# A change to a kernel

A Trainium2 kernel in raw Bass. Each change is traced through the code before it is run; then its result is given, and at the end why.

## The inputs

From the reference program:

~~~python
D_MODEL = 2048
BATCH = 1
SEQ = 256
DEPTH = 1
HEAD_DIM = 128
N_HEADS_TOTAL = D_MODEL // HEAD_DIM
N_HEADS_A = N_HEADS_TOTAL // 2
N_HEADS_B = N_HEADS_TOTAL - N_HEADS_A
DIFF_QK_DIM = HEAD_DIM // 2
WIDTH_A = N_HEADS_A * HEAD_DIM
WIDTH_B = N_HEADS_B * HEAD_DIM
MIX_WIDTH = WIDTH_A + WIDTH_B
IN_PROJ_WIDTH = 3 * WIDTH_A + 3 * WIDTH_B
DILATED_PATTERNS = ((128, 1), (512, 4), (2048, 16))
D_FF = -(-8 * D_MODEL // (3 * 256)) * 256
ROPE_THETA = 10000.0
RMS_EPS = 1e-6
Q_BLOCK = 128
MLSTM_HEADS = 8
MLSTM_QK_DIM = 128
MLSTM_V_DIM = 256
MLSTM_QK_WIDTH = MLSTM_HEADS * MLSTM_QK_DIM
MLSTM_V_WIDTH = MLSTM_HEADS * MLSTM_V_DIM
CHUNK = 64
CONV_WIDTH = D_MODEL
CONV_GROUPS = 16
CONV_K = 3
EPS = 1e-6
SPLIT_WIDTHS = (
    MLSTM_QK_WIDTH, MLSTM_QK_WIDTH,
    MLSTM_V_WIDTH, MLSTM_V_WIDTH, MLSTM_V_WIDTH,
    MLSTM_HEADS, MLSTM_HEADS,
    CONV_WIDTH, CONV_WIDTH, CONV_WIDTH, CONV_WIDTH,
    D_MODEL, D_MODEL,
)
IN_WIDTH = sum(SPLIT_WIDTHS)
def setup_inputs(seed=0):
    out = dict(first_inputs(seed))
    for name, value in second_inputs(seed + 1).items():
        if name != "x":
            out[name + "_2"] = value
    return out
def setup_inputs(seed=0):
    import zlib
    import numpy as np
    out = dict(_drawn_inputs(seed))
    spreads = {}
    factors = {'g_pre_attn': 3.55,
     'g_out_a': 4.558,
     'lambda_q1': 4.378,
     'lambda_k1': 8.0,
     'lambda_q2': 200.0,
     'g_subln_b': 6.363,
     'g_post_attn': 3.449,
     'g_pre_ffn': 2.77,
     'g_post_ffn': 3.972,
     'norm1_w_2': 6.491,
     'b_ada_2': 5.319,
     'headnorm_w_2': 200.0,
     'lambda_k2': 3.005}
    for name, (base, spread) in spreads.items():
        noise = np.random.default_rng([zlib.crc32(name.encode()), seed]).standard_normal(out[name].shape)
        drawn = base * np.exp(spread * noise) if base else spread * noise
        out[name] = __import__('jax').numpy.asarray(drawn.astype(out[name].dtype))
    for name, factor in factors.items():
        out[name] = (out[name] * factor).astype(out[name].dtype)
    return out
~~~

## The kernel

This version passes the check below. Parts that the changes do not touch are left out, as marked.

~~~python
import math
from collections import namedtuple
from contextlib import ExitStack
import numpy as np
import concourse.bass as bass
from concourse import mybir
F32 = mybir.dt.float32
F32R = mybir.dt.float32r
I32 = mybir.dt.int32
ALU = mybir.AluOpType
ACT = mybir.ActivationFunctionType
AX = mybir.AxisListType
RADD = bass.bass_isa.ReduceOp.add
P = 128
D = 2048
S = 256
NT = S // P
NK = D // P
HD = 128
NH = 8
QKD = 64
MIXW = NH * HD
# ... lines 23 to 28 left out
GAB_AT = 16400
LAMBDA_INIT = 0.8 - 0.6 * math.exp(0.0)
EPS = 1e-6
BIG = 1e30
SQUARES_BOUND = 3.4028235e38 / 256
RAWS = 4
HLS = 4
OUT_BOUND = 1.9e19
ADA_CHUNKS, ADA_OF_C, ADA_FIRST = 144, 96, 32
GATE_AT = (32, 80, 128)
MOD_AT = (48, 96)
TWO_PI_1 = 6.28125
TWO_PI_2 = float(np.float32(np.floor((2 * math.pi - TWO_PI_1) * 2 ** 21) / 2 ** 21))
TWO_PI_3 = float(np.float32(2 * math.pi - TWO_PI_1 - TWO_PI_2))
ROUND = 1.5 * 2 ** 23
Q_K, V_AT, CONV, O_AT, Z_AT, GATE_B, GATE_A, PROJ_B, PROJ_A, OUT_2 = 0, 4, 8, 24, 28, 32, 36, 40, 44, 48
GROUPS_2 = 52
HALVES_2 = 8 * GROUPS_2
EVAC = 11
SWITCHES = {PROJ_B: 0, PROJ_A: 1, OUT_2: 2}
W_IN_COLS = [3072, 4096, 3584, 4608, 5120, 5632, 0, 1024, 512, 1536, 2048, 2560]
QK_GROUPS = [0, 1, 2, 3, 6, 7, 8, 9]
V_GROUPS = [4, 5, 10, 11]
W_OUT_CHUNKS = [(0, 2), (0, 3), (1, 2), (1, 3), (2, 2), (2, 3), (1, 0), (1, 1), (2, 0), (2, 1), (0, 0), (0, 1),
                (3, 0), (3, 1), (3, 2), (3, 3)]
EARLY = 4
DIRECT = (0, 1, 2, 3)
DIRECT_PAIRS = 6
ADA_BEHIND = list(range(20, 64))
ADA_ORDER = [*range(62), *range(64, 78), 62, 63, 78, 79, *range(80, 144)]
ADA_WITH_FFN = 76
UNITS_AT = 40
def first_half(h):
    if h < 8 * EARLY:
        n, g = divmod(h, EARLY)
    else:
        g, n = divmod(h, 8)
    return g, n, n == 0, n == 7
def first_bank(g):
    return 2 * g if g < EARLY else 2 * (g % 2)
def is_direct(h):
    if h >= 8 * EARLY:
        return False
    g, n, *_ = first_half(h)
    return g in DIRECT and n < DIRECT_PAIRS
def qk_turn_bank(i, t):
# ... lines 75 to 86 stand in the diff
def unit_at(h, off):
    n, r = divmod(h - UNITS_AT - off, 4)
    return n if r == 0 and 0 <= n < NH else None
def dilated_at(h, off):
    for i in range(NH):
        if h - off == (74 + 2 * i if i < 4 else 76 + 2 * i):
# ... lines 93 to 100 stand in the diff
    if g < O_AT:
        j, t = divmod(g - CONV, 4)
        return "w_in_2", CONV_AT + 2048 * (2, 0, 3, 1)[t] + 512 * j
    if g < Z_AT:
        return "w_in_2", 4096 + 512 * (g - O_AT)
    if g < GATE_B:
        return "w_in_2", 6144 + 512 * (g - Z_AT)
    if g < GATE_A:
        return "w_in_2", GAB_AT + 2048 + 512 * (g - GATE_B)
    if g < PROJ_B:
        return "w_in_2", GAB_AT + 512 * (g - GATE_A)
    return ("w_proj_b_2", "w_proj_a_2", "w_out_2")[(g - PROJ_B) // 4], 512 * (g % 4)
def left_at(h):
    g, n = divmod(h - EVAC, 8)
    return g if n == 0 and 0 <= g < GROUPS_2 else None
def head_at(h, off):
    n, r = divmod(h - 44 - off, 12)
    return n if r == 0 and 0 <= n < MH else None
def conv_at(h, off):
    j, r = divmod(h - off - (8 * (CONV + 3) + EVAC), 32)
    return 4 * j + r // 2 if 0 <= j < 4 and r % 2 == 0 and r < 8 else None
def conv_turn_at(h):
    j, r = divmod(h - 1 - (8 * (CONV + 3) + EVAC), 32)
    return (j, r) if 0 <= j < 4 and r < 16 else None
SPLIT = (1, 2)
TURNS = [[(n, (u,)) for u in range(NT) for n in range(first)] + [(n, (0, 1)) for n in range(first, 8)] for first in SPLIT]
PARTS_BEFORE = 14
PARTS_SWITCH = PARTS_BEFORE + sum(len(order) for order in TURNS)
ROOT_OUT, ROOT_ROWS, ROOT_LAST = ((2, 4), (6, 8)), ((3, 5), (7, 9)), (10, 11)
def turn_no(t, n, u):
    order = TURNS[t]
    return len(TURNS[0]) * t + 1 + next(i for i, (m, us) in enumerate(order) if m == n and u in us)
def positions_of(us):
    return slice(us[0] * P, (us[-1] + 1) * P)
BLOCKS = [(a, b) for a in range(4) for b in range(4)]
def quarter_at(h, first, off):
    n, r = divmod(h - off - 8 * first, 8)
    return n if r == 0 and 0 <= n < 4 else None
class Section:
    def __init__(self, plan, name, body, n_iter, groups=0):
        self.name, self.body, self.n_iter, self.groups = name, body, n_iter, groups
        self.leads_direct = name in ("ffn", "second")
        self.n_chunks = len(body)
        self.n_halves = 2 * sum(kind == "W" for kind, *_ in body)
        self.n_ada = sum(kind == "A" for kind, *_ in body)
        assert self.n_chunks % RAWS == 0 and self.n_halves % HLS == 0
# ... lines 147 to 149 left out
        for j, (kind, *what) in enumerate(body):
# ... lines 151 to 160 left out
        self.before = list(plan.last)
# ... lines 162 to 175 left out
    def half(self, i, off):
        return self.half0 + i * self.n_halves + off
    def ada_chunk(self, i, off=0):
        return self.ada0 + i * self.n_ada + off
    def group(self, i, off=0):
        return self.group0 + i * self.groups + off
# ... lines 182 to 235 left out
def turned_at(h):
    g, part = divmod(h - 22, 16)
    return (g, part) if 0 <= g < 11 else None
def build(nc, x, c_rows, pos_cols, smalls, lambda_q1, lambda_k1, lambda_q2, lambda_k2,
# ... lines 240 to 243 left out
    with ctx:
# ... lines 245 to 249 left out
        PS = ctx.enter_context(nc.psum_tensor("PS", [P, 8, 512], F32))
# ... lines 251 to 261 left out
        MIXC = sb("MIXC", [P, 2])
# ... lines 263 to 265 left out
        SMALL = sb("SMALL", [P, 224])
        WIFH = sb("WIFH", [P, NK, 16], F32R)
        WIFL = sb("WIFL", [P, NK, 16], F32R)
        READ = sb("READ", [P, 8 * EARLY])
# ... lines 270 to 284 left out
        RA0 = lambda i: SMALL[:, 16 + 2 * i:18 + 2 * i]
# ... lines 286 to 288 left out
        def region(at, *shape):
            n = int(np.prod(shape))
            assert at + n <= RF, (at, shape)
            v = R[:, at:at + n]
# ... lines 293 to 305 left out
        VO = region(0, NT, 2048)
# ... lines 307 to 310 left out
        QT = [region(at + 1024 * n, 4, S) for at in (8192, 4096) for n in range(4)]
        PART = region(4096, NT, 512)
        MTB = region(8192, NH, S)
# ... lines 314 to 319 left out
        PT = region(16384, 8, 384)
# ... lines 321 to 324 left out
        OCB = region(20608, 2, HD)
        ONES_SQUARE = region(20608, P)
        C_IN = region(13312, 2048)[0:1, :]
        OCA = [region(14336 + 256 * n, NT, HD) for n in range(4)]
# ... lines 329 to 358 left out
        names = """small_in c_in x_in x_in_1 ms_0 root_0 rstd_0 xn_0 mixc_ready c_silu c_spread cact_ready attn_in pos_in mask_in cs_done angles_done lam_ready
# ... lines 360 to 362 left out
            qk_t qt_ready s_done neg_ready exp_done t_ready attn_ready r_ready pt_t pt_ready pv_done o_done oc_ready ssq_done
# ... lines 364 to 391 left out
        def as_it_is(h):
            n, g = divmod(h, EARLY)
            return WHOLE[:, (n * len(DIRECT) + DIRECT.index(g)) % 4, :]
# ... lines 395 to 408 left out
        def _(sp):
# ... lines 410 to 444 left out
            for it in sec.items:
                g, k = it["what"]
                _, at = source_of(g)
                if k == 0 and g < PROJ_B:
                    if g >= 4:
                        sp.wait_ge(s.group_out, left(g - 4))
                    sp.dma_start(BIAS4[:, g % 4, :], b_in_2[0:1, at:at + 512].to_broadcast([P, 512]))\
# ... lines 452 to 454 left out
            for n, (u, cols) in enumerate(((0, slice(0, 1024)), (0, slice(1024, 2048)), (1, slice(0, 512)), (1, slice(512, 1280)))):
# ... lines 456 to 459 left out
        def _(pool):
# ... lines 461 to 467 left out
            for n, v in enumerate((lambda_q1, lambda_k1, lambda_q2, lambda_k2)):
# ... lines 469 to 471 left out
            pool.wait_ge(s.s_done, NH)
# ... lines 473 to 491 left out
        def _(act):
            link = chain(act, s.act_chain)
            def hi_half(sec, i, it, hf):
# ... lines 495 to 498 left out
                if is_direct(h):
                    wait(act, s.half_used, h + 1 - 4 * EARLY // len(DIRECT))
                    act.activation(as_it_is(h), whole, ACT.Copy).then_inc(s.hi_ready, 1)
                    return
                wait(act, s.half_used, h + 1 - HLS)
                act.activation(HI[:, (it["half"] + hf) % HLS, :], whole, ACT.Copy).then_inc(s.hi_ready, steps(sec, it, hf))
# ... lines 505 to 510 left out
            def down_halves():
                sec = secs["down"]
                for it in sec.items:
# ... lines 514 to 518 left out
                    act.activation(XH[:, k % 4, :], FT[:, k, :], ACT.Copy).then_inc(s.xs_hi, 1)
# ... lines 520 to 539 left out
            def modulate_rows(t, n, us):
# ... lines 541 to 547 left out
                for kk in range(2):
                    k = 2 * n + kk
                    m = act.activation(modulated(n, us)[:, kk, :], turned_to(t, n, us)[:, kk, :], ACT.Identity,
                                       bias=MOD[:, MOD_AT[t] + k:MOD_AT[t] + k + 1], scale=SCALE[:, k:k + 1])
                m.then_inc(s.pair_out, 1)
            def turned_high(t, n, us):
                act.wait_ge(s.pair_out, turn_no(t, n, us[0]))
                act.activation(XH[:, 2 * n:2 * n + 2, positions_of(us)], modulated(n, us), ACT.Copy).then_inc(s.xh_ready, 1)
# ... lines 556 to 569 left out
            for n in range(2):
                act.wait_ge(s.c_spread, n + 1)
                m = act.activation(C_ROW[:, 1024 * n:1024 * n + 1024], PS[:, 2 * n:2 * n + 2, :].rearrange("p b n -> p (b n)"), ACT.Copy)
# ... lines 573 to 582 left out
            act.activation(XN[:, 1, :], X[:, 1, :], ACT.Copy, scale=RSTD[:, 1:2]).then_inc(s.rows_normed, 1)
            for b in range(4):
                act.wait_ge(s.src_t, b + 1)
                act.activation(XT[:, 4 * b:4 * b + 4, :], PS[:, 2 * b:2 * b + 2, :].rearrange("p b (k t) -> p (b k) t", t=S),
                               ACT.Copy).then_inc(s.xt_out, 1)
# ... lines 588 to 595 left out
            def x_pair(n):
                act.wait_ge(s.mod_ready, n + 1)
                if n == 0:
                    act.wait_ge(s.xt_out, 4)
                for k in (2 * n, 2 * n + 1):
                    link(act.activation(XT[:, k, :], XT[:, k, :], ACT.Identity, bias=MOD[:, 2 * k:2 * k + 1], scale=SCALE[:, k:k + 1]))
                act.activation(XH[:, 2 * n:2 * n + 2, :], XT[:, 2 * n:2 * n + 2, :], ACT.Copy).then_inc(s.xh_ready, 1)
            def v_evac(i):
                g = V_GROUPS[i]
                act.wait_ge(s.half_used, 8 * g + 8)
                at = 1024 * (i < 2) + 512 * (i % 2)
                act.activation(VO[:, :, at:at + 512], PS[:, first_bank(g):first_bank(g) + 2, :], ACT.Copy).then_inc(s.v_out, 1)
            def qk_evac(i, t):
                act.wait_ge(s.qk_t, 2 * i + t + 1)
                scale = 1.0 if i % 2 else -float(QKD if i < 4 else HD) ** -0.5
                act.activation(QT[i][:, 2 * t:2 * t + 2, :], PS[:, qk_turn_bank(i, t), :].rearrange("p (k t) -> p k t", t=S), ACT.Copy,
                               scale=scale).then_inc(s.qt_ready, 1)
            def unit_exps(n):
                act.wait_ge(s.neg_ready, n + 1)
                for m in range(2):
                    for u in range(NT):
                        sc, v = 4 * n + 2 * m + u, PU[n % 2][m][:, P * u:P * u + P * (u + 1)]
                        act.activation(v, v, ACT.Exp, bias=NEG(sc), scale=-1.0, accum_out=DEN(sc)).then_inc(s.exp_done, 1)
            def unit_pt(n):
                act.wait_ge(s.pt_t, n + 1)
                wait(act, s.pv_done, n - 1)
                act.activation(PT[:, 6 + n % 2, :], PS[:, 6, 0:384], ACT.Copy).then_inc(s.pt_ready, 1)
            def unit_out(n):
                act.wait_ge(s.pv_done, n + 1)
                act.wait_ge(s.r_ready, n + 1)
                at = 1024 + n * HD
                for u in range(NT):
                    m = act.activation(VO[:, u, at:at + HD], PS[:, 7, u * HD:u * HD + HD], ACT.Copy, scale=RB(n, 0)[:, u:u + 1])
                m.then_inc(s.o_done, 1)
            def unit_square(n):
                act.wait_ge(s.oc_ready, n + 1)
                for u in range(NT):
                    act.activation(OCB[:, u, :], OCB[:, u, :], ACT.Square, scale=1.0 / 16,
                                   accum_out=HSQ[:, 16 * u + NH + n:16 * u + NH + n + 1]).then_inc(s.ssq_done, 1)
            def dilated_exps(i):
                act.wait_ge(s.neg_ready, NH + i + 1)
                for u in range(NT):
                    sc, nk = 32 + 2 * i + u, P * (u + 1)
                    act.activation(PX[:, sc % 4, 0:nk], PX[:, sc % 4, 0:nk], ACT.Exp, bias=NEG(sc), scale=-1.0,
                                   accum_out=DEN(sc)).then_inc(s.exp_done, 1)
            def dilated_pt(i):
                act.wait_ge(s.pt_t, NH + i + 1)
# ... lines 643 to 652 stand in the diff
                for u in range(NT):
                    v = OCA[i % 4][:, u, :]
                    act.activation(v, v, ACT.Square, scale=1.0 / 16, accum_out=HSQ[:, 16 * u + i:16 * u + i + 1])\
                       .then_inc(s.ssq_done, 1)
            def head_root(n, slots):
                act.wait_ge(s.head_ms, n + 1)
                v = HROOT.rearrange("p (u h) -> p u h", u=NT)[:, :, slots]
                act.activation(v, v, ACT.Sqrt, scale=1.0 / 65536).then_inc(s.head_root, 1)
            def head_norm(n, slots):
                act.wait_ge(s.mix_rstd, n + 1)
                for slot in slots:
                    at = slot * HD
                    for u in range(NT):
                        v = VO[:, u, at:at + HD]
                        m = act.activation(v, v, ACT.Copy, scale=HROOT[:, 16 * u + slot:16 * u + slot + 1])
                m.then_inc(s.mix_ready, 1)
            def mtb_evac(t):
                act.wait_ge(s.mix_t, t + 1)
                act.activation(MTB[:, 2 * t:2 * t + 2, :], PS[:, 4, :].rearrange("p (k t) -> p k t", t=S), ACT.Copy,
                               scale=MIXC[:, 1:2]).then_inc(s.mtb_ready, 1)
            def mixb_hi(t):
                act.wait_ge(s.half_used, 88 + 4 + t + 1)
                act.wait_ge(s.mtb_ready, t + 1)
                act.activation(XH[:, 8 + 2 * t:10 + 2 * t, :], MTB[:, 2 * t:2 * t + 2, :], ACT.Copy).then_inc(s.xh_ready, 1)
            def mixa_hi(b):
                act.wait_ge(s.half_used, 88 + 2 * b + 2)
                act.wait_ge(s.mix_t, 5 + b)
                act.activation(XH[:, 4 * b:4 * b + 4, :], PS[:, 4:6, :].rearrange("p b (k t) -> p (b k) t", t=S), ACT.Copy,
                               scale=MIXC[:, 0:1]).then_inc(s.xh_ready, 1)
            def part_evac():
                act.wait_ge(s.half_used, 100)
                act.activation(PART, PS[:, 0:2, :], ACT.Copy).then_inc(s.part_out, 1)
            def out_squares(n, g, src, used, us=range(NT)):
                if g == 0:
                    act.wait_ge(s.y0_ready, 1)
                wait(act, s.wo_sq, 2 * n)
                for u in us:
                    if g == 3 and u == 0:
                        act.wait_ge(s.first_rows, 1)
                    else:
# ... lines 693 to 699 stand in the diff
                if (n := unit_at(h, 14)) is not None:
                    unit_square(n)
                if (n := unit_at(h, 12)) is not None:
                    unit_out(n)
                if (n := unit_at(h, 10)) is not None:
# ... lines 705 to 715 stand in the diff
                if h == 84:
                    head_root(0, slice(NH, 2 * NH))
                if 85 <= h < 89:
                    head_norm(0, range(NH + 2 * (h - 85), NH + 2 * (h - 85) + 2))
                if 92 <= h < 96:
                    mtb_evac(h - 92)
                if h == 100:
                    head_root(1, slice(0, 4))
                if h == 101:
                    head_norm(1, range(0, 4))
                if h == 103:
                    mixa_hi(0)
                    part_evac()
                if h == 108:
                    head_root(2, slice(4, 8))
                if h == 109:
                    head_norm(2, range(4, 8))
                if h == 111:
                    mixa_hi(1)
                if h == 115:
                    out_squares(0, 1, PS[:, 2:4, :], 112)
                if h == 119:
                    out_squares(1, 2, PS[:, 0:2, :], 116)
                if h == 124:
                    out_squares(2, 0, VO[:, :, 0:512], 120)
            act.wait_ge(s.mixc_ready, 1)
            act.wait_ge(s.xt_out, 4)
            for h in range(sec.n_halves + 4):
                if 96 <= h < 100:
                    mixb_hi(h - 96)
                if h == 0:
                    hi_half(sec, 0, FIRST_W[0], 0)
                    hi_half(sec, 0, FIRST_W[0], 1)
                if h < 8 * EARLY and h % EARLY == 0:
                    x_pair(h // EARLY)
                if 2 <= h < sec.n_halves:
                    hi_half(sec, 0, FIRST_W[h // 2], h % 2)
                if h == 22:
                    tables()
                if h == 39:
                    lambda_exps()
                beside_first(h)
            def to_ffn():
                sec = secs["ffn"]
                out_squares(3, 3, PS[:, 0:2, :], 128, (0,))
# ... lines 761 to 812 left out
            for it in sec.items:
# ... lines 814 to 816 left out
                for hf in range(2):
# ... lines 818 to 822 left out
                    at = h % 16
                    if g and at == 3:
# ... lines 825 to 835 left out
            def exp_m():
                act.wait_ge(s.sum_m, 1)
                act.activation(ROWE, ROWE, ACT.Exp, scale=-1.0).then_inc(s.en_ready, 1)
            def m_exp(n):
                act.wait_ge(s.w_x, n + 1)
                for u, v in enumerate((WX[:, 0:256], WX[:, 256:384])):
                    act.activation(v, v, ACT.Exp, scale=-1.0, bias=MCOL[:, 0, u, n:n + 1]).then_inc(s.w_e, 1)
            def conv_last_tap(k):
                act.wait_ge(s.conv_t, k // 4 + 1)
                wait(act, s.conv_ready, k - 1)
                act.activation(CONV_Y[:, k % 2, :], UCT[:, k % 4, :], ACT.Copy, scale=COL[:, 80 + k:81 + k]).then_inc(s.conv_y, 1)
# ... lines 847 to 865 left out
            def gate_sigmoid(g):
                act.wait_ge(s.group_out, left(g))
                at = 2048 + 512 * (g - GATE_B) if g < GATE_A else 512 * (g - GATE_A)
                v = GAB[:, :, at:at + 512]
                act.activation(v, v, ACT.Sigmoid).then_inc(s.gates_sig, 1)
            def last_merged_out():
                act.wait_ge(s.merge_t, 1)
                act.activation(YT[:, 12:16, :], PS[:, 4:6, :].rearrange("p b (k t) -> p (b k) t", t=S),
                               ACT.Copy).then_inc(s.mt_ready, 1)
# ... lines 875 to 880 left out
            def split_pair_hi(g, n):
# ... lines 882 to 884 left out
                elif g == PROJ_A:
                    act.wait_ge(s.hat_ready, n // 2 + 1)
                    for k in (2 * n, 2 * n + 1):
                        m = act.activation(XH[:, k, :], HAT(k), ACT.Copy, scale=COL2[:, k:k + 1])
# ... lines 889 to 892 left out
                act.activation(XH[:, 2 * n:2 * n + 2, :], stationary(g, n), ACT.Copy).then_inc(s.xh_ready, 1)
            def beside(h):
                if h == 4:
                    act.wait_ge(s.m_in, 48)
                    act.activation(WIFH[:], WIF, ACT.Copy).then_inc(s.wif_hi, 1)
# ... lines 898 to 939 left out
            act.activation(v, v, ACT.Copy, scale=RSTD[:, 1:2]).then_inc(s.last_ready, 1)
# ... lines 941 to 943 left out
        def _(pe):
# ... lines 945 to 958 left out
            def narrow_high(sec, h, n, bank, start, us):
                pe.wait_ge(s.hi_ready, sec.half(0, h) + 1)
                for kk in range(2):
                    hi = by_turns(HI[:, h % HLS, kk * 512:(kk + 1) * 512])
                    for u in us:
                        rows = slice(u * P, (u + 1) * P)
                        pe.matmul(PS[:, bank + u, :], XH[:, 2 * n + kk, rows], hi, start=start and kk == 0, stop=False)
                        pe.matmul(PS[:, bank + u, :], XL[:, 2 * n + kk, rows], hi, start=False, stop=False)
            def narrow_low(sec, h, n, bank, stop, us):
                pe.wait_ge(s.lo_ready, sec.half(0, h) + 1)
                for kk in range(2):
                    lo = by_turns(LO[:, h % HLS, kk * 512:(kk + 1) * 512])
                    for u in us:
                        m = pe.matmul(PS[:, bank + u, :], XH[:, 2 * n + kk, u * P:(u + 1) * P], lo, start=False,
                                      stop=stop and kk == 1)
# ... lines 974 to 979 left out
            def narrow_direct(sec, h, n, bank, start, stop):
                pe.wait_ge(s.hi_ready, sec.half(0, h) + 1)
                for kk in range(2):
                    for u in range(NT):
                        m = pe.matmul(PS[:, bank + u, :], XT[:, 2 * n + kk, u * P:(u + 1) * P],
                                      as_it_is(h)[:, kk * 512:(kk + 1) * 512], start=start and kk == 0,
                                      stop=stop and kk == 1)
# ... lines 987 to 1017 left out
            def turn(u, k):
                at = (k % 2) * S + u * P
                return pe.transpose(PS[:, k // 2, at:at + P], XN[:, u, k * P:(k + 1) * P], IDENT[:])
            def turn_pair(t, n, us, rows):
# ... lines 1022 to 1024 left out
                for kk in range(2):
                    for i, u in enumerate(us):
                        m = pe.transpose(turned_to(t, n, us)[:, kk, i * P:(i + 1) * P], XN[:, u, (2 * n + kk) * P:(2 * n + kk + 1) * P],
# ... lines 1028 to 1056 left out
            used = [0]
            def bank_7_free():
                wait(pe, s.o_done, used[0])
            sec = secs["first"]
            def qk_turn(i, t):
# ... lines 1062 to 1065 left out
                for kk in range(2):
                    for u in range(NT):
                        cols = slice((2 * t + kk) * P, (2 * t + kk + 1) * P)
                        m = pe.transpose(PS[:, qk_turn_bank(i, t), kk * S + u * P:kk * S + (u + 1) * P], QKY[i % 2][:, u, cols], IDENT[:])
                m.then_inc(s.qk_t, 1)
            def unit_score(n):
                pe.wait_ge(s.qt_ready, 7 + n // 4)
                if n == 0:
                    pe.wait_ge(s.qk_out, 3)
                wait(pe, s.neg_ready, n)
                for u in range(NT):
                    for m in range(2):
                        rows, nk = slice(QKD * ((n + m) % 2), QKD * ((n + m) % 2) + QKD), P * (u + 1)
                        ins = pe.matmul(PS[:, SCORE_BANKS[m], P * u:P * u + nk], QT[2 * m][rows, n // 2, u * P:(u + 1) * P],
                                        QT[2 * m + 1][rows, n // 2, 0:nk], start=True, stop=True, skip_group_check=True)
                ins.then_inc(s.s_done, 1)
            def unit_turn(n):
                pe.wait_ge(s.attn_ready, n + 1)
                pe.wait_ge(s.qt_ready, 8)
                wait(pe, s.pt_ready, n)
                for k in range(3):
                    m = pe.transpose(PS[:, 6, k * P:(k + 1) * P], PU[n % 2][0][:, k * P:(k + 1) * P], IDENT[:])
                m.then_inc(s.pt_t, 1)
            def unit_pv(n):
                at = 1024 + n * HD
                pe.wait_ge(s.v_out, 1 + n // 4)
                pe.wait_ge(s.pt_ready, n + 1)
                bank_7_free()
                used[0] += 1
                for u in range(NT):
                    for kk in range(u + 1):
                        m = pe.matmul(PS[:, 7, u * HD:(u + 1) * HD], PT[:, 6 + n % 2, (u + kk) * P:(u + kk + 1) * P],
                                      VO[:, kk, at:at + HD], start=kk == 0, stop=kk == u, skip_group_check=True)
                m.then_inc(s.pv_done, 1)
            def dilated_score(i):
                pe.wait_ge(s.qt_ready, (12 if i < 4 else 16) - (i % 4 < 2))
                pe.wait_ge(s.neg_ready, NH + i)
                q, k = QT[4 + i // 4 * 2], QT[5 + i // 4 * 2]
                for u in range(NT):
                    nk = P * (u + 1)
                    m = pe.matmul(PS[:, 5, u * P:u * P + nk], q[:, i % 4, u * P:(u + 1) * P], k[:, i % 4, 0:nk], start=True,
                                  stop=True, skip_group_check=True)
                m.then_inc(s.s_done, 1)
            def dilated_turn(i):
                pe.wait_ge(s.exp_done, 32 + 2 * i + 2)
                pe.wait_ge(s.pt_ready, NH + i)
                for u in range(NT):
                    for kk in range(u + 1):
                        m = pe.transpose(PS[:, 6, (u + kk) * P:(u + kk + 1) * P], PX[:, 2 * i % 4 + u, kk * P:(kk + 1) * P], IDENT[:])
                m.then_inc(s.pt_t, 1)
            def dilated_pv(i):
# ... lines 1117 to 1127 stand in the diff
                pe.wait_ge(s.mix_ready, t + 1)
                pe.wait_ge(s.neg_ready, NH)
                wait(pe, s.mtb_ready, t)
                for kk in range(2):
                    at = 1024 + (2 * t + kk) * HD
                    for u in range(NT):
                        m = pe.transpose(PS[:, 4, kk * S + u * P:kk * S + (u + 1) * P], VO[:, u, at:at + HD], IDENT[:])
                m.then_inc(s.mix_t, 1)
            def mixa_turn(b):
                pe.wait_ge(s.mix_ready, 5 + b)
                pe.wait_ge(s.mtb_ready, 4)
                pe.wait_ge(s.neg_ready, 2 * NH)
                if b:
                    pe.wait_ge(s.x_ready, 13)
                for kk in range(4):
                    for u in range(NT):
                        m = pe.transpose(PS[:, 4 + kk // 2, kk % 2 * S + u * P:kk % 2 * S + (u + 1) * P],
# ... lines 1145 to 1151 stand in the diff
                if (n := unit_at(h, 6)) is not None:
# ... lines 1153 to 1161 stand in the diff
                if 88 <= h < 92:
                    mixb_turn(h - 88)
                if h == 99:
                    mixa_turn(0)
                if h == 107:
                    mixa_turn(1)
            for h in range(sec.n_halves):
                if h < 96:
                    g, n, start, stop = first_half(h)
                    bank = first_bank(g)
                    if start and g >= EARLY:
                        before = g - 4 if g < 6 else g - 2
                        if before in QK_GROUPS:
                            pe.wait_ge(s.qk_out, QK_GROUPS.index(before) + 1)
                            if before in QK_GROUPS[4:]:
                                pe.wait_ge(s.qt_ready, 2 * QK_GROUPS.index(before) + 2)
                        else:
                            pe.wait_ge(s.v_out, V_GROUPS.index(before) + 1)
                    if start and g == 5:
                        pe.wait_ge(s.qt_ready, 6)
                    if g == 0:
                        pe.wait_ge(s.xh_ready if n < DIRECT_PAIRS else s.x_ready, n + 1)
                    if h == 8 * EARLY:
                        pe.wait_ge(s.x_ready, 8)
                else:
                    g, k = W_OUT_CHUNKS[(h - 96) // 2]
                    n = 2 * k + h % 2
                    bank = 2 if h // 4 in (25, 27, 29) else 0
                    start, stop = h in (96, 100, 104, 116, 120), h in (99, 111, 115, 119, 127)
                    if h < 100:
                        pe.wait_ge(s.x_ready, 8 + n - 3)
                    if h == 96:
                        pe.wait_ge(s.v_out, 3)
                    if h == 100:
                        pe.wait_ge(s.v_out, 4)
                    if h == 104:
                        pe.wait_ge(s.part_out, 1)
                    if h in (108, 110):
                        pe.wait_ge(s.x_ready, 13 if h == 108 else 14)
                    if h in (116, 120):
                        pe.wait_ge(s.wo_out, 1 if h == 116 else 2)
                if h == sec.n_halves - 4:
                    for i in range(4):
                        m = narrow(sec, h + i, n + i, bank, False, i == 3, (0,))
                    m.then_inc(s.first_rows, 1)
                if is_direct(h):
# ... lines 1208 to 1253 left out
            def gate_columns(pair):
                pe.wait_ge(s.wif_lo, 1)
                for k in (2 * pair, 2 * pair + 1):
                    for n, (a, b) in enumerate(((WIFH, XH), (WIFH, XL), (WIFL, XH))):
# ... lines 1258 to 1260 left out
            def row_turn():
                pe.wait_ge(s.en_ready, 1)
                for g, src in enumerate((ROWR, ROWE)):
# ... lines 1264 to 1282 left out
            def last_merged_turn():
                for kk in range(4):
                    for u in range(NT):
                        at = S * (kk % 2) + u * P
                        m = pe.transpose(PS[:, 4 + kk // 2, at:at + P], GAB[:, u, (12 + kk) * P:(13 + kk) * P], IDENT[:])
# ... lines 1288 to 1310 left out
            def first_half_of_second(h, u):
# ... lines 1312 to 1314 left out
                for kk in range(2):
                    m = pe.matmul(PS[:, bank_of(0) + u, :], modulated(h, (u,))[:, kk, :],
                                  RAW[:, it["slot"], 1024 * h + 512 * kk:1024 * h + 512 * kk + 512], start=h + kk == 0, stop=False)
# ... lines 1318 to 1344 left out
        def _(dve):
# ... lines 1346 to 1356 left out
            def ada_chunk(sec, it):
# ... lines 1358 to 1364 left out
                for n, at in enumerate(GATE_AT):
                    if a == at + NK - 1:
# ... lines 1367 to 1387 left out
            def turn(rows, columns, part):
                for a, b in part:
# ... lines 1390 to 1393 left out
            def f_turn(g, part):
                if part == 0:
# ... lines 1396 to 1398 left out
                m = turn(lambda a, b: rows[q32(a), :, :, q32(b)], lambda b, a: columns[q32(b), :, :, q32(a)], BLOCKS[part:part + 1])
                if part == 15:
                    m.then_inc(s.f_t, 1)
            def down_low():
                sec = secs["down"]
                for it in sec.items:
# ... lines 1405 to 1410 left out
                    for hf in range(2):
# ... lines 1412 to 1414 left out
                        if (part := turned_at(secs["ffn"].n_halves + it["half"] + hf)) is not None:
                            f_turn(*part)
# ... lines 1417 to 1434 left out
            def modulation(no, n, first, last, done):
                at = MOD_AT[n - 1]
                shift, scale = slice(at + first, at + last), slice(at + 16 + first, at + 16 + last)
                dve.wait_ge(s.ada_step, done)
                link(dve.tensor_tensor(MOD[:, shift], MOD[:, shift], BCOL[:, shift], ALU.add))
                link(dve.tensor_tensor(MOD[:, scale], MOD[:, scale], BCOL[:, scale], ALU.add))
                dve.scalar_tensor_tensor(out=SCALE[:, first:last], in0=MOD[:, scale], scalar=1.0,
# ... lines 1442 to 1451 left out
            def to_ffn():
# ... lines 1453 to 1456 left out
                residual_piece(VO, 0, 0)
                residual_piece(VO, 0, 1)
# ... lines 1459 to 1467 left out
                residual_piece(VO, 1, 0)
                residual_piece(VO, 1, 1)
# ... lines 1470 to 1553 left out
            def wrapped(quarter, dst):
# ... lines 1555 to 1558 left out
                for part in (TWO_PI_2, TWO_PI_3):
                    link(dve.scalar_tensor_tensor(out=dst, in0=ANK, scalar=-part, in1=dst, op0=ALU.mult, op1=ALU.add))
# ... lines 1561 to 1598 left out
            def rope(i):
# ... lines 1600 to 1602 left out
                half, tab = (QKD // 2, 64) if i < 4 else (HD // 2, 0)
# ... lines 1604 to 1649 left out
            def unit_clamp(n):
                dve.wait_ge(s.o_done, n + 1)
                wait(dve, s.ssq_done, 2 * n)
                dve.tensor_scalar(OCB, VO[:, :, 1024 + n * HD:1024 + n * HD + HD], OUT_BOUND, -OUT_BOUND,
                                  ALU.min, ALU.max).then_inc(s.oc_ready, 1)
            def dilated_max(i):
                dve.wait_ge(s.s_done, NH + i + 1)
                dve.wait_ge(s.pt_t, NH + i - 1)
# ... lines 1658 to 1661 left out
            def dilated_factors(i):
                dve.wait_ge(s.exp_done, 32 + 2 * i + 2)
                dve.reciprocal(RA0(i), DEN(32 + 2 * i, 2)).then_inc(s.r_ready, 1)
            def dilated_clamp(i):
                dve.wait_ge(s.o_done, NH + i + 1)
                if i >= 4:
                    dve.wait_ge(s.ssq_done, 16 + 2 * (i - 4) + 2)
                dve.tensor_scalar(OCA[i % 4], VO[:, :, i * HD:i * HD + HD], OUT_BOUND, -OUT_BOUND, ALU.min, ALU.max)\
                   .then_inc(s.oc_ready, 1)
            def head_mean(n, slots, done):
                v, w = (t.rearrange("p (u h) -> p u h", u=NT)[:, :, slots] for t in (HROOT, HSQ))
                dve.wait_ge(s.ssq_done, done)
                link(dve.tensor_scalar(v, w, SQUARES_BOUND, 256.0 / HD, ALU.min, ALU.mult))
                dve.tensor_scalar(v, v, EPS, None, ALU.add).then_inc(s.head_ms, 1)
                link(dve.tensor_scalar(w, w, SQUARES_BOUND, 1.0 / 256, ALU.is_lt, ALU.mult))
            def head_rstd(n, slots):
                v, w = (t.rearrange("p (u h) -> p u h", u=NT)[:, :, slots] for t in (HROOT, HSQ))
                dve.wait_ge(s.head_root, n + 1)
                link(dve.reciprocal(v, v))
                dve.tensor_tensor(v, v, w, ALU.mult).then_inc(s.mix_rstd, 1)
            def out_gain(n, g, u=0):
                cols = slice(512 * g, 512 * g + 512)
                gain = GGA[:, cols].unsqueeze(1).to_broadcast([P, NT, 512])
                bank = 2 if g == 1 else 0
                if g == 3:
                    dve.wait_ge(s.wo_sq, 2 * n + 1 + u)
                    dve.tensor_tensor(VO[:, u, cols], PS[:, bank + u, :], GGA[:, cols], ALU.mult).then_inc(s.wo_out, 1)
                    return
                dve.wait_ge(s.wo_sq, 2 * n + 2)
                if g == 0:
                    dve.tensor_tensor(VO[:, :, cols], VO[:, :, cols], gain, ALU.mult).then_inc(s.wo_out, 1)
                else:
                    dve.tensor_tensor(VO[:, :, cols], PS[:, bank:bank + 2, :], gain, ALU.mult).then_inc(s.wo_out, 1)
            def out_first_group():
                dve.wait_ge(s.half_used, 120)
                dve.wait_ge(s.part_out, 1)
                dve.tensor_tensor(VO[:, :, 0:512], PS[:, 2:4, :], PART, ALU.add).then_inc(s.y0_ready, 1)
            def beside_first(h):
                if h == 38:
                    lambdas()
                if h == 43:
                    factor()
                if h in ROPE_AT:
                    rope(ROPE_AT.index(h))
                if (n := unit_at(h, 13)) is not None:
                    unit_clamp(n)
                if (n := unit_at(h, 7)) is not None:
# ... lines 1709 to 1715 stand in the diff
                if (i := dilated_at(h, 4)) is not None:
                    dilated_max(i)
                if h == 83:
                    head_mean(0, slice(NH, 2 * NH), 16)
                if h == 84:
                    head_rstd(0, slice(NH, 2 * NH))
                if h == 99:
                    head_mean(1, slice(0, 4), 24)
                if h == 100:
                    head_rstd(1, slice(0, 4))
                if h == 103:
                    mixa_low(0)
                if h == 107:
                    head_mean(2, slice(4, 8), 32)
                if h == 108:
                    head_rstd(2, slice(4, 8))
                if h == 111:
                    mixa_low(1)
                if h == 116:
                    dve.wait_ge(s.gg_in, 16)
                    out_gain(0, 1)
                if h == 120:
                    out_gain(1, 2)
                if h == 123:
                    out_first_group()
                if h == 125:
                    out_gain(2, 0)
                if h == 129:
                    dve.wait_ge(s.xh_ready, 8)
                    modulation(1, 1, 0, 14, ADA_WITH_FFN)
            for it in sec.items:
                if it["kind"] == "A":
                    ada_chunk(sec, it)
                    if it["ada"] == 0:
                        first_rstd_0()
                        first_columns()
                        first_rstd_1()
                    if it["ada"] == 13:
                        angles()
                        wrapped(0.0, SIN)
                    if it["ada"] == 17:
                        wrapped(0.25, COS)
                    if it["ada"] < ADA_FIRST and it["ada"] % 4 == 3:
                        first_scale(it["ada"] // 4)
                    continue
# ... lines 1761 to 1776 left out
            for it in sec.items:
# ... lines 1778 to 1781 left out
                for hf in range(2):
# ... lines 1783 to 1789 left out
                    if (part := turned_at(h)) is not None:
                        f_turn(*part)
# ... lines 1792 to 1839 left out
            def m_turn(n, part):
                if part == 0:
# ... lines 1842 to 1846 left out
                m = turn(lambda a, b: rows[q32(a), :, :, n, q32(b)], lambda b, a: columns[q32(b), :, :, q32(a)], BLOCKS[4 * part:4 * part + 4])
                if part == 3:
                    m.then_inc(s.mq_ready, 1)
            def conv_turn(j, part):
                src, dst = (UC, UCT) if part < 8 else (BG, YT[:, 4 * j:4 * j + 4, :])
                if part == 0:
# ... lines 1853 to 1855 left out
                at = 2 * (part % 8)
                m = turn(lambda a, b: rows[q32(a), :, :, q32(b)], lambda b, a: columns[q32(b), :, :, q32(a)], BLOCKS[at:at + 2])
                if part == 15:
                    m.then_inc(s.conv_t, 1)
            def ha_turn(i, part):
                if part == 0:
                    dve.wait_ge(s.ha_ready, i + 1)
                for u in range(NT):
                    rows = V2[:, u, 2 * i:2 * i + 2, 0:MV].rearrange("p h (k c) -> p h k c", c=P)
                    columns = QK2[:, :, 512 * i:512 * i + 512].rearrange("p h (k t) -> p h k t", t=S)[:, :, :, u * P:u * P + P]
                    m = turn(lambda a, b: rows[q32(a), :, :, q32(b)], lambda b, a: columns[q32(b), :, :, q32(a)],
                             BLOCKS[2 * part:2 * part + 2])
                if part == 7:
                    m.then_inc(s.hat_ready, 1)
            def merge_turn(i, part):
                if part == 0:
# ... lines 1872 to 1874 left out
                m = turn(lambda a, b: rows[q32(a), :, :, q32(b)], lambda b, a: columns[q32(b), :, :, q32(a)],
                         BLOCKS[4 * part:4 * part + 4])
                if part == 3:
# ... lines 1878 to 1979 left out
            def beside(h):
# ... lines 1981 to 1999 left out
                if (part := conv_turn_at(h)) is not None:
                    conv_turn(*part)
                for off in range(4):
                    if (n := head_at(h, 1 + off)) is not None:
                        m_turn(n, off)
                    if (i := quarter_at(h, PROJ_A, 13 + off)) is not None and i < 3:
                        merge_turn(i, off)
# ... lines 2007 to 2016 left out
                for off in range(8):
                    if (i := quarter_at(h, Z_AT, 15 + off)) is not None:
                        ha_turn(i, off)
# ... lines 2020 to 2030 left out
            def last_rows(u):
# ... lines 2032 to 2042 left out
                last = dve.tensor_tensor(v, v, NORMF[:, cols], ALU.mult)
# ... lines 2044 to 2062 left out
def laid_out(inputs):
# ... lines 2064 to 2096 left out
    def second():
        for g in range(GROUPS_2):
            name, at = source_of(g)
            for k in range(0, NK, 4):
                yield [(even_first if g + k else np.asarray)(rows(w[name][:, at:at + 512], k, 4))]
# ... lines 2102 to 2113 left out
def inverse_frequencies():
    return np.concatenate([(np.float32(10000.0) ** (-np.arange(n, dtype=np.float32) / np.float32(n))).astype(np.float32)
                           for n in (HD // 2, QKD // 2)])[None, :]
# ... lines 2117 to 2141 left out
~~~

## The check

Each version is built for the chip and then run in the instruction-level simulator with its race detector on. The run must end, and the outputs must be finite and agree with the reference within bounds. A version can fail by a data race, a semaphore race, a deadlock, NaN or inf, wrong values, a read of memory that it has not written, or a refusal by the build. The simulator fills memory that was never written with NaN and refuses most reads of bytes that still belong to an earlier tile.

## Change 1, to the kernel above

~~~diff
--- before.py
+++ after.py
@@ -75,12 +75,9 @@
     return 3 if i < 3 else 6 if i == 3 else first_bank(QK_GROUPS[i]) + t
 SCORE_BANKS = (5, 4)
 ROPE_AT = [31, 33, 35, 37, 59, 67, 75, 83]
-QK_TURN_AT = [(32, 33), (34, 35), (37, 38), (39, 40), (58, 60), (66, 68), (74, 76), (82, 84)]
+QK_TURN_AT = [(32, 33), (34, 35), (37, 38), (39, 40), (58, 58), (66, 66), (74, 74), (82, 82)]
 def qk_turn_at(h, off):
-    for i, at in enumerate(QK_TURN_AT):
-        if h - off in at:
-            return i, at.index(h - off)
-    return None
+    return [(i, t) for i, at in enumerate(QK_TURN_AT) for t in range(2) if h - off == at[t]]
 def v_at(h):
     g, r = divmod(h - EVAC, 8)
     return V_GROUPS.index(g) if r == 0 and g in V_GROUPS else None
@@ -93,8 +90,7 @@
             return i
     return None
 def dilated_pv_at(h, off):
-    i = h - off
-    return i - 89 if 89 <= i < 93 else i - 93 if 97 <= i < 101 else None
+    return {90: (0, 1), 92: (2, 3), 98: (4, 5), 100: (6, 7)}.get(h - off, ())
 def source_of(g):
     if g < CONV:
         return "w_in_2", 512 * g
@@ -643,10 +639,11 @@
                 act.wait_ge(s.pv_done, NH)
                 act.activation(PT[:, i, :], PS[:, 6, 0:384], ACT.Copy).then_inc(s.pt_ready, 1)
             def dilated_out(i):
-                act.wait_ge(s.pv_done, NH + i + 1)
+                act.wait_ge(s.pv_done, NH + i // 2 * 2 + 2)
                 act.wait_ge(s.r_ready, NH + i + 1)
                 for u in range(NT):
-                    m = act.activation(VO[:, u, i * HD:i * HD + HD], PS[:, 7, u * HD:u * HD + HD], ACT.Copy, scale=RA0(i)[:, u:u + 1])
+                    m = act.activation(VO[:, u, i * HD:i * HD + HD], PS[:, 7, (2 * (i % 2) + u) * HD:(2 * (i % 2) + u + 1) * HD], ACT.Copy,
+                                       scale=RA0(i)[:, u:u + 1])
                 m.then_inc(s.o_done, 1)
             def dilated_square(i):
                 act.wait_ge(s.oc_ready, NH + i + 1)
@@ -693,7 +690,7 @@
                         act.wait_ge(s.half_used, used)
                     act.activation(JUNKW[:, u, :], src[:, u, :], ACT.Square, accum_out=SQG[:, u, g:g + 1]).then_inc(s.wo_sq, 1)
             def beside_first(h):
-                if (part := qk_turn_at(h, 4)) is not None:
+                for part in qk_turn_at(h, 4):
                     qk_evac(*part)
                 if (i := v_at(h)) is not None:
                     v_evac(i)
@@ -705,11 +702,11 @@
                     unit_pt(n)
                 if (n := unit_at(h, 5)) is not None:
                     unit_exps(n)
-                if (i := dilated_pv_at(h, 6)) is not None:
+                for i in dilated_pv_at(h, 6):
                     dilated_square(i)
-                if (i := dilated_pv_at(h, 4)) is not None:
+                for i in dilated_pv_at(h, 4):
                     dilated_out(i)
-                if (i := dilated_at(h, 7)) is not None:
+                if (i := dilated_at(h, 8)) is not None:
                     dilated_pt(i)
                 if (i := dilated_at(h, 5)) is not None:
                     dilated_exps(i)
@@ -1117,11 +1114,12 @@
                 at = i * HD
                 pe.wait_ge(s.v_out, 3 + i // 4)
                 pe.wait_ge(s.pt_ready, NH + i + 1)
-                bank_7_free()
-                used[0] += 1
+                if i % 2 == 0:
+                    bank_7_free()
+                    used[0] += 2
                 for u in range(NT):
                     for kk in range(u + 1):
-                        m = pe.matmul(PS[:, 7, u * HD:(u + 1) * HD], PT[:, i, (u + kk) * P:(u + kk + 1) * P], VO[:, kk, at:at + HD],
+                        m = pe.matmul(PS[:, 7, (2 * (i % 2) + u) * HD:(2 * (i % 2) + u + 1) * HD], PT[:, i, (u + kk) * P:(u + kk + 1) * P], VO[:, kk, at:at + HD],
                                       start=kk == 0, stop=kk == u, skip_group_check=True)
                 m.then_inc(s.pv_done, 1)
             def mixb_turn(t):
@@ -1145,7 +1143,7 @@
                                          VO[:, u, (4 * b + kk) * HD:(4 * b + kk + 1) * HD], IDENT[:])
                 m.then_inc(s.mix_t, 1)
             def beside_first(h):
-                if (part := qk_turn_at(h, 0)) is not None:
+                for part in qk_turn_at(h, 0):
                     qk_turn(*part)
                 if (n := unit_at(h, 8)) is not None:
                     unit_pv(n)
@@ -1153,9 +1151,9 @@
                     unit_turn(n)
                 if (n := unit_at(h, 0)) is not None:
                     unit_score(n)
-                if (i := dilated_pv_at(h, 0)) is not None:
+                for i in dilated_pv_at(h, 0):
                     dilated_pv(i)
-                if (i := dilated_at(h, 3)) is not None:
+                if (i := dilated_at(h, 4)) is not None:
                     dilated_turn(i)
                 if (i := dilated_at(h, 0)) is not None:
                     dilated_score(i)
@@ -1709,7 +1707,7 @@
                     unit_combine(n)
                 if (n := unit_at(h, 4)) is not None:
                     unit_max(n)
-                if (i := dilated_pv_at(h, 5)) is not None:
+                for i in dilated_pv_at(h, 5):
                     dilated_clamp(i)
                 if (i := dilated_at(h, 6)) is not None:
                     dilated_factors(i)
~~~

### Trace

1. Hunks in order.
 - `QK_TURN_AT` entries 4 to 7 put both turns on one half (58, 66, 74, 82); `qk_turn_at` returns a list.
 - `dilated_pv_at` returns pairs at 90, 92, 98, 100, formerly singles at 89..92 and 97..100.
 - `dilated_out` waits for the pair's `pv_done` and reads bank 7 at columns `(2*(i%2)+u)*HD`.
 - The ACT callers become loops; `dilated_pt` moves from offset 7 to 8.
 - `dilated_pv` takes bank 7 once per pair and writes the same new columns.
 - The PE callers become loops; `dilated_turn` moves from offset 3 to 4.
 - The DVE clamp caller becomes a loop.

2. Bank 7 layout. The largest index is i%2=1, u=1: columns 384..511, exactly the end of a 512-column fp32 bank. i=0 uses 0..255 and i=1 uses 256..511. The ACT slice has the same formula, so reader and writer agree.

3. Does `start` in the second member spoil the first? The Trainium skill's PSUM page says a first matmul clears the written-bits of the whole bank, not the data. For each (i,u) the group is closed before the next starts: u=0 has one matmul, u=1 has kk=0 with start and then kk=1 adding. No partial sum is open across a clear, so pv(0)'s values stand while pv(1) runs.

4. Can ACT read bank 7 while PE writes it? `pe.wait_ge`-style `bank_7_free()` runs for even i. After the units `used[0]`=8. pv(0) waits `o_done`≥8, and used becomes 10. pv(2) waits ≥10 (out(0) and out(1)), pv(4) ≥12, pv(6) ≥14, ending at 16 as before. On the other side out(0) and out(1) both wait `pv_done`≥8+0+2=10; out(2), out(3) wait 12; out(6), out(7) wait 16. The odd pv has no wait, but no reader can start before it finishes. Closed both ways.

5. VO overwrite. `dilated_out(i)` writes VO columns i*128, which pv(i) reads as V. The pair wait covers pv(i). pv(1) reads columns 128..255, and out(0) starts after it. No race.

6. PT, PX and bank 6. Turn(i) waits `pt_ready`≥8+i, and `dilated_pt` waits `pt_t`≥8+i+1, so bank 6 alternates at any offset. `dilated_max(i)` waits `pt_t`≥8+i-1, so turn(i-2) has read that pair of PX slots. PT slot i is filled before pv by `pt_ready`≥8+i+1.

7. OCA. Clamp writes slot i%4; i and i+1 differ. Clamps 4 and 5 wait `ssq_done`≥18 and 20, the squares of 0 and 1. Clamp(i) waits `o_done`≥8+i+1, square waits `oc_ready`≥8+i+1; DVE and ACT both run in ascending i, so the counts name the right items.

8. Deadlock by the moved halves. ACT at iteration h needs `half_used`≥h-3, so PE paused ahead of half p can count on ACT reaching p+3. Is the pair at 90 fed? pv(0) needs `v_out` 3, made by v_evac(2) at 80+11=91, which waits `half_used` 88. PE has finished 91 halves. Turn(5) at 90 needs pt(4) at ACT 92 (`half_used` 89), which needs turn(4) at PE 88. Score(7) needs `neg_ready` 15 from max(6) at DVE 92, fed by score(6) at 88 and turn(4).

9. `mixb_turn(1)` at PE 89 needs `mtb_evac(0)` at ACT 92 (`half_used` 89), behind pt(4), whose turn was at 88. `mixb_turn(2)` at 90 needs ACT 93, which first runs exps(6), from DVE 92. `mixb_turn(3)` at 91 needs ACT 94, which first runs out(0), out(1) (pv at 90) and pt(5) (turn at 90). All producers precede their waiters.

10. PE 92: pv(2) needs `o_done` 10 from ACT 94, `half_used` 91, reached. Turn(6) needs pt(5), also ACT 94. PE 94: turn(7) needs pt(6) at ACT 96, which sits behind squares 0 and 1 (clamps at DVE 95, outs at ACT 94) and outs 2 and 3 (pv at 92). `mixb_hi(0)` there needs 93 halves. Reached.

11. PE 98: pv(4) needs `v_out` 4 from ACT 99 (`half_used` 96). ACT 98 holds squares 2 and 3, fed by clamps at DVE 97, and pt(7), fed by turn(7) at 94. `head_mean(1, ..., 24)` at DVE 99 needs 16+8 squares, finished at ACT 98. PE 99 `mixa_turn(0)` needs `head_norm(1)` at ACT 101 (`half_used` 98). PE 100: pv(6) needs `o_done` 14 from ACT 102 (`half_used` 99). The tail: outs 6 and 7 at ACT 104, clamps at DVE 105, squares at ACT 106, and `head_mean(2, ..., 32)` at DVE 107. It fits.

12. The doubled turns. For i=4 the banks are `first_bank(6)+t` = 0 and 1; for i=5, 2 and 3; i=6, 0 and 1; i=7, 2 and 3. Distinct banks, so ACT evacuating t=0 does not meet PE writing t=1. Evacuation reads after `qk_t`≥2i+t+1: 9 and 10 for i=4, in PE order. Reuse: group 8 at 64 waits `qt_ready` 10, evacuated at ACT 62; group 11 at 88 waits 16, evacuated at ACT 86. Score(4) at PE 84 needs 15 from ACT 86 (`half_used` 83).

13. Does the second turn wait on the first's evacuation? If it waited `qt_ready` 9 at PE 58, ACT 62 would need `half_used` 59, and PE has finished 59 halves there: no hang. The opening waits of `qk_turn` are left out. Bank 3 (i<3) and bank 6 need such a wait, at entries that are unchanged; the two-bank choice for i≥4 needs none. The printed lines do not show a hang.

14. rope(4) at DVE 59 needs `half_used` about 56, so PE 58 can wait for it, as its first turn already did at that half. QT[4]'s second part is written two iterations sooner; its earlier tenants in the region are not fully printed.

15. The printed lines give no fault. The riskiest new access is the unguarded odd `dilated_pv` into bank 7, closed by `pv_done, NH + i // 2 * 2 + 2` and the even member's `bank_7_free()`. What remains is the unseen wait in `qk_turn`, which could only appear as a hang. The forecast is a pass.

Verdict before the run: it passes the check (chance of passing: 75 in 100).

### Result

The version passed the check.

## Why change 1 passed

A near version failed with a data race:

~~~text
PsumBankConflict: PSUM bank conflict (core 0): Activation READ(PS) and the earlier PE WRITE(PS) both use PSUM bank 7, partitions 0-31, and nothing orders them: the earlier instruction is PE instruction #1168 and engine Activation is only synchronized with PE instructions through #1165.
Prior Instruction I-5785 :  PE Matmult out=[dt.float32@PS_set+3968:[[4096, 128], [1, 128]]] in=[dt.float32@R_set+2176:[[20880, 128], [1, 128]], dt.float32@R_set+17024:[[20880, 128], [1, 128]]] start_tensor_calc=False stop_tensor_calc=True tile_size=(128, 128) tile_position=(0, 0)  update:S[pv_done]++1
[cut]
~~~

From that version to this one:

~~~diff
--- before.py
+++ after.py
@@ -640,5 +640,5 @@
                 act.activation(PT[:, i, :], PS[:, 6, 0:384], ACT.Copy).then_inc(s.pt_ready, 1)
             def dilated_out(i):
-                act.wait_ge(s.pv_done, NH + i + 1)
+                act.wait_ge(s.pv_done, NH + i // 2 * 2 + 2)
                 act.wait_ge(s.r_ready, NH + i + 1)
                 for u in range(NT):
~~~

The easiest place to break was PSUM bank 7. The change puts two heads side by side there, and the odd `dilated_pv` no longer calls `bank_7_free()`, so PE writes columns 256 to 511 right after the even head fills 0 to 255. Disjoint columns do not help: the Trainium skill's PSUM page says two engines on one bank and quadrant collide whatever bytes they touch.

The line that holds is `act.wait_ge(s.pv_done, NH + i // 2 * 2 + 2)`. `dilated_out(0)` waits for 10, so both heads are finished before ACT reads. The next pair's even head waits `o_done` 10, so PE does not return early.

The near version had `NH + i + 1`, so `dilated_out(0)` waited only for 9. Its message names the odd head's write: PS offset 3968 is bank 7 (3584) plus 384, the odd head's u=1. R offset 17024 is 16384 + 384 + 256, that is `PT[:, 1, ...]`, and 2176 is `VO` at kk=1, column 128. Hence PE #1168 is the last of the three matmuls of `dilated_pv(1)`, and #1165 fits the last of `dilated_pv(0)`. The reader is likely `dilated_out(0)`; the message does not print it.

On a chip. No chip run of this version is shown, and a pass in the simulator leaves that open.

The trace in hindsight. The forecast was right. Step 4 decided it: it set `pv_done`≥10 against the pair and `o_done` 10, 12, 14 against the next pairs, and step 15 named that wait, with the even member's `bank_7_free()`, as what closes the access. The near run confirms the `pv_done` wait; it does not test the `o_done` side.

Step 4 has one false phrase: "The odd pv has no wait". The code still gives it `pe.wait_ge(s.v_out, 3 + i // 4)` and `pe.wait_ge(s.pt_ready, NH + i + 1)`; what it lacks is the bank wait. The conclusion stands.

Step 13 rested on the left-out opening of `qk_turn`, and step 14 on a guessed "about 56" and an unprinted region. The pass settles in the simulator that neither hangs nor corrupts; what those lines say stays unseen. Step 15 went too far in saying that only the unseen wait remained and that it "could only appear as a hang": step 14 had left the earlier tenants of the `QT[4]` region open, and a fault there would be a race or wrong values.

To carry over. When two producers' results are packed into one PSUM bank and the second drops its bank wait, check that the first result's reader on another engine waits for the second producer too, since disjoint columns of one bank and quadrant still collide.
